# A change to a kernel

A Trainium2 kernel in raw Bass. Each change is traced through the code before it is run; then its result is given, and at the end why.

## The inputs

From the reference program:

~~~python
D_MODEL = 1024
BATCH = 1
SEQ = 256
DEPTH = 1
GRID_W = 64
CTX_LEN = 256
NORM_EPS = 1e-6
N_MOD = 6
NA_HEADS = 16
NA_HEAD_DIM = 64
NA_WIDTH = NA_HEADS * NA_HEAD_DIM
NA_KH = 8
NA_KW = 16
ROPE_BASE = 10000.0
SSD_WIDTH = 2 * D_MODEL
SSD_HEAD_DIM = 64
SSD_HEADS = SSD_WIDTH // SSD_HEAD_DIM
SSD_GROUPS = 4
SSD_STATE = 128
SSD_CONV = 5
SSD_CHUNK = 128
SSD_XBC = SSD_WIDTH + 2 * SSD_GROUPS * SSD_STATE
N_EXPERTS = 16
EXPERT_FF = 2048
EC_CAPACITY_FACTOR = 2
IN_COLS = 3 * NA_WIDTH + SSD_WIDTH + SSD_XBC + 2 * SSD_HEADS + 2 * D_MODEL
DEPTH_2 = 2
HEAD_DIM = 64
A_HEADS = 4
A_VDIM = 2 * HEAD_DIM
B_HEADS = 8
B_BRANCHES = ((128, 1), (512, 4), (2048, 16))
B_BLOCK = 128
C_HEADS = 16
C_Q_RANK = 384
C_KV_RANK = 256
C_NOPE = 64
C_ROPE = 32
C_VDIM = 64
C_SCALE = (C_NOPE + C_ROPE) ** -0.5
IDX_HEADS = 8
IDX_DIM = 64
IDX_ROPE = 32
TOPK_MAX = 256
Q_BLOCK = 128
D_FF = 4 * D_MODEL
PLE_DIM = 256
ROPE_THETA = 10000.0
EPS = 1e-6
N_EVEN = (DEPTH_2 + 1) // 2
F32 = jnp.float32
def setup_inputs(seed=0):
    out = dict(first_inputs(seed))
    for name, value in second_inputs(seed + 1).items():
        if name != "x":
            out[name + "_2"] = value
    return out
def setup_inputs(seed=0):
    import zlib
    import numpy as np
    out = dict(_drawn_inputs(seed))
    spreads = {}
    factors = {'norm_post_ffn': 3.268,
     'na_rpb': 7.136,
     'ssd_d_skip': 4.442,
     'g_cq_2': 2.743,
     'g_ckv_2': 5.435}
    for name, (base, spread) in spreads.items():
        noise = np.random.default_rng([zlib.crc32(name.encode()), seed]).standard_normal(out[name].shape)
        drawn = base * np.exp(spread * noise) if base else spread * noise
        out[name] = jnp.asarray(drawn.astype(out[name].dtype))
    for name, factor in factors.items():
        out[name] = (out[name] * factor).astype(out[name].dtype)
    return out
~~~

## The kernel

This version passes the check below. Parts that the changes do not touch are left out, as marked.

~~~python
from contextlib import ExitStack
import numpy as np
import concourse.bass as bass
from concourse import mybir
F32 = mybir.dt.float32
F32R = mybir.dt.float32r
ALU = mybir.AluOpType
ACT = mybir.ActivationFunctionType
AX = mybir.AxisListType
P = 128
L = 256
TT = L // P
D = 1024
KT = D // P
# ... lines 15 to 18 left out
SLOT = 4096
WORK = 29120
NA_HEADS, GRID_W, NA_KH, NA_KW = 16, 64, 8, 16
SSD_W, SSD_HEADS, SSD_G, SSD_N, CONV = 2048, 32, 4, 128, 5
GB = SSD_W // SSD_G // P
# ... lines 24 to 33 left out
ADA_FIRST, ADA_SET = 4, 4
# ... lines 35 to 97 left out
def layouts(v):
# ... lines 99 to 125 left out
    dr = r[None, :] - r[:, None] + NA_KH - 1
    dc = np.clip(w[None, :] - w[:, None] + NA_KW - 1, 0, 2 * NA_KW - 2)
    bias = np.where(ok[None], a["na_rpb"][0][:, dr, dc], f(NEG)).astype(f)
# ... lines 129 to 139 left out
    for n, kt in (("gate", 2), ("up", 2), ("down", 4)):
        w = a["w_exp_" + n][0]
        out["w_e" + n] = w.reshape(NE, 4, kt, P, w.shape[2]).transpose(0, 1, 3, 2, 4).reshape(NE, 4, P, SLOT)
# ... lines 143 to 163 left out
def build(nc, d, out):
    es = ExitStack()
    with es:
# ... lines 167 to 172 left out
        ring = sb("ring", [P, SLOTS, SLOT])
        ring_parts = nc.alloc_sbuf_tensor_at("ring_parts", [P, SLOTS, SLOT], F32R, offset=ring_at)
        work_at = next_byte()
        work = sb("work", [P, WORK])
# ... lines 177 to 199 left out
        bank = [es.enter_context(nc.psum_tensor(f"bank{i}", [P, 512], F32)) for i in range(8)]
# ... lines 201 to 203 left out
        tab_na = work[:, WORK - 8 * L:WORK - 4 * L].rearrange("p (i l) -> p i l", l=L)
# ... lines 205 to 210 left out
        class Region:
            def __init__(self, at=0, end=WORK):
                self.at, self.end = at, end
            def take(self, *dims):
                n = int(np.prod(dims))
                v = work[:, self.at:self.at + n]
                self.at += n
                assert self.at <= self.end, self.at
                if len(dims) == 1:
                    return v
                names = "abcde"[:len(dims)]
                return v.rearrange(f"p ({' '.join(names)}) -> p {' '.join(names)}", **dict(zip(names, dims)))
        aside_in, pcol_in, ctx_in = sem("aside_in"), sem("pcol_in"), sem("ctx_in")
# ... lines 224 to 260 left out
            enter_stage(eng, who)
        ADA_AFTER = {"q0": (), "k0": (4, 5), "v0": (6, 7), "q1": (), "k1": (8, 9), "v1": (10, 11)}
        GROUP, groups = {}, 0
        for name, n in ([(f"{t}{h}", 4) for h in (0, 1) for t in "qkv"] + [("dt", 1)]
                        + [(f"{t}{g}", n) for g in range(SSD_G) for t, n in (("xs", 4), ("bc", 2), ("z", 4))]
                        + [("gates", 16), ("na", 8), ("ssd", 8)]
                        + [("aq", 4), ("ak", 4), ("av", 2), ("bq", 4), ("bk", 4), ("bv", 2), ("up0", 32), ("ple0", 4)]
                        + [("cin", 4), ("qi", 8), ("uk", 8), ("uv", 4), ("uq", 16), ("up1", 32), ("ple1", 5)]):
            GROUP[name] = groups
            groups += n
        CHUNK, chunks, NAME_OF = {}, [], {}
        used = [0]
        SPLIT = []
        def chunk(name, src, kt, n, released=None, split=False):
            if released is None:
                used[0] += 1
                released = (chunk_used, used[0])
            CHUNK[name] = len(chunks)
            NAME_OF[len(chunks)] = name
            chunks.append((src, kt, n, released))
# ... lines 281 to 287 stand in the diff
        def shape_of(name):
            return ASIDE[name][2:4] if name in ASIDE else chunks[CHUNK[name]][1:3]
        def wait_loaded(eng, name):
            if name in ASIDE:
                eng.wait_ge(aside_in, ASIDE_IN + 16 * (ASIDE[name][0] + 1))
            else:
                eng.wait_ge(slot_full[CHUNK[name] % SLOTS], slot_count(CHUNK[name]))
        def ada_chunk(i):
            chunk(f"ada{i}", d["w_ada"][0, i], KT, 512, (ada_ready, i + 1))
        for i in range(ADA_FIRST):
            ada_chunk(i)
        def feature_chunks(name, w, first, n, group):
            for u in range(n):
                chunk(f"{name}_{u}", w[0, first + u], KT, 256, (gemm_ready, group + 2 * u + 2), f"{name}_{u}" != "aq_0")
        def token_chunks(name, w, h, group_end):
            for u in range(2):
                chunk(f"{name}_{u}", w[u, h], 4, 512, (gemm_ready, group_end) if u else None, True)
        def narrow_chunk(name, src, n, group_end):
            chunk(name, src, KT, n, (gemm_ready, group_end), True)
        for h in (0, 1):
            for i, t in enumerate("qkv"):
# ... lines 309 to 320 left out
        feature_chunks("gates", d["w_in_g"], 0, 8, GROUP["gates"])
# ... lines 322 to 366 left out
        for i, n in enumerate(("aq", "ak", "av", "bq", "bk", "bv")):
# ... lines 368 to 387 left out
        def halves_of(name, memory):
            kt, n = shape_of(name)
            if name in ASIDE:
                return [m[:, 0:kt * n] for m in asides[ASIDE[name][4]][memory is ring_parts]]
            return [memory[:, CHUNK[name] % SLOTS, i * SLOT // 2:i * SLOT // 2 + kt * n] for i in range(2)]
# ... lines 393 to 426 left out
        def feat_groups(pe, name, blocks, rows, t0, t1, first, n_groups, ready=None):
# ... lines 428 to 504 left out
        hn = work[:, 0:KT * L].rearrange("p (k l) -> p k l", k=KT)
        xnm = work[:, KT * L:KT * L + TT * D].rearrange("p (t n) -> p t n", t=TT)
# ... lines 507 to 509 left out
        def root_of_rows(act, halves, junk, c, done, squared=None, first=0, scale=1.0, between=None):
            link = stepper(act, act_step)
            for h, (ready, n, src) in enumerate(halves):
# ... lines 513 to 688 left out
        c_whole = work[:, AFTER_H:AFTER_H + KT * L].rearrange("p (k l) -> p k l", k=KT)
# ... lines 690 to 718 left out
        def ada_act(act):
            act.dma_start(x_early, d["x"].rearrange("(t p) n -> p t n", p=P)).then_inc(x_in, 16)
            act.wait_ge(aside_in, 32)
# ... lines 722 to 758 left out
        def ada_set(pe, i, b, row=0):
            wait_chunk(pe, f"ada{i}")
            w = slot(f"ada{i}")
            left = 2 * (ADA_SET - 1 - row)
            for k in range(KT):
                j = k % 4
                last = pe.matmul(b[32 * j:32 * j + 32, :], sT[:, k, left:left + 32], w[:, k, :], start=k < 4 and row == 0, stop=k >= 4,
# ... lines 766 to 776 left out
        def ada_pe(pe):
            pe.wait_ge(sT_ready, 1)
            ada_set(pe, 0, bank[0], 0).then_inc(ada_ready, 1)
            pe.wait_ge(aside_in, 32)
# ... lines 781 to 789 left out
        def ada_dve(dve):
# ... lines 791 to 793 left out
            dve.wait_ge(aside_in, 32)
# ... lines 795 to 856 left out
        ROPE0 = WORK - 4 * L
        raw = work[:, ROPE0:ROPE0 + 2 * L].rearrange("p (i l) -> p i l", i=2)
        rp = work[:, ROPE0 + 2 * L:WORK].rearrange("p (i l) -> p i l", i=2)
# ... lines 860 to 894 left out
        def rope_dve(dve, cos, sin, outs):
# ... lines 896 to 904 left out
            for i, (dst, p0, p1) in enumerate(outs):
# ... lines 906 to 953 left out
        def att_dve(dve, A, after, lam_of=None, between={}):
# ... lines 955 to 1018 left out
        def head_values(A, v, PT, heads, causal, first, store, banks=(4, 5)):
# ... lines 1020 to 1333 left out
        zs = r3.take(GB, L)
# ... lines 1335 to 1337 left out
        conv = r3.take(5, 2, L)
        convC = r3.take(L)
        bst = r3.take(TT, P)
        xdt = r3.take(2, TT, GB * P)
        xw = r3.take(2, TT, GB * P)
        h0 = r3.take(2, GB * P)
        yoff = r3.take(TT, GB * P)
        yo2 = r3.take(GB * P)
# ... lines 1346 to 1353 left out
        sp = work[:, dt_at:dt_at + 6 * 256].rearrange("p (i t h) -> p i t h", i=6, t=4)
# ... lines 1355 to 1358 left out
        nega = work[:, q_at:q_at + 64]
# ... lines 1360 to 1365 left out
        (pad_zero, conv_done, conv_silu, xt_ready, xt_done, xw_done, h0_ready, h0_done, yoff_ready, yoff_done, cb_ready,
         cb_done, seg_lowered, seg_exp, seg_done, y_ready, y_gated, y_sq, y_tot, y_std, y_norm) = (sem(n) for n in (
             "pad_zero", "conv_done", "conv_silu", "xt_ready", "xt_done", "xw_done", "h0_ready", "h0_done", "yoff_ready",
             "yoff_done", "cb_ready", "cb_done", "seg_lowered", "seg_exp", "seg_done", "y_ready", "y_gated", "y_sq",
             "y_tot", "y_std", "y_norm"))
        abc_in = [sem(f"abc_in{i}") for i in range(2)]
        XB = GB + 2
        MORE = 2
        SPARE_END = AFTER_N + (MORE + 1) * SLOT
        r4 = Region(AFTER_Y)
        r4.take(GATES_AT - AFTER_Y)
        assert r4.at == GATES_AT
        gT = r4.take(16, L)
        SPARE_AT = (AFTER_N + MORE * SLOT, SPARE_END)
        assert r4.at <= SPARE_END
# ... lines 1381 to 1395 left out
        def conv_of(b):
            return conv[:, b] if b < 5 else convC.unsqueeze(1)
        def x_block(pe, g, b):
            name, i, t1 = ((f"xs{g}", b, 2 * L), (f"b{g}", 0, 2 * L), (f"c{g}", 0, L))[max(0, b - GB + 1)]
# ... lines 1400 to 1415 left out
        def dt_sums(pe):
            pe.wait_ge(dt_ready, 1)
            F, B = slice(0, 32), slice(32, 64)
            def total(col, terms):
                for i, (m, tile, cols) in enumerate(terms):
# ... lines 1421 to 1436 left out
        def dt_exp_act(act):
            act.activation(nega, heads[:, 0:64], ACT.Exp).then_inc(dt_table, 1)
            act.wait_ge(dt_rest, 1)
            act.activation(sp[:, 2], sp[:, 1], ACT.Exp).then_inc(dt_table, 1)
        def dt_log_act(act):
            act.wait_ge(dt_rest, 2)
            act.activation(sp[:, 4], sp[:, 3], ACT.Ln).then_inc(dt_table, 1)
# ... lines 1444 to 1449 left out
        dt_x, dt_na, dt_e, dt_u, dt_ln, dt_t = (sp[:, i] for i in range(6))
# ... lines 1451 to 1489 left out
        def ssd_pool(pool):
# ... lines 1491 to 1498 left out
            pool.wait_ge(y_ready, GB * SSD_G)
            grow_pool_in(pool, 0, gdiag4)
            pool.dma_start(masks[:, :, :], d["masks"]).then_inc(tab_in, 16)
            pool.wait_ge(gemm_ready, GROUP["gates"] + GATES)
            pool.dma_start(tab, d["tab"][:, 4:8, :]).then_inc(tab_in, 16)
        GATES = 16
        def pair_product(pe, g, blk):
            nb = GB * g + blk
            o = bank[4 + blk % 2]
            pe.wait_ge(yoff_done, g + 1)
            if blk >= 2:
                pe.wait_ge(y_gated, nb - 1)
# ... lines 1511 to 1514 left out
            for dr in range(2):
                for s, c0, c1, l0 in TILES_OF[dr]:
                    for side in range(2):
                        r = 2 * blk + side
                        last = pe.matmul(o[64 * side:64 * side + 64, l0:l0 + (c1 - c0) * P], xdt[:, dr, s, r * HD:(r + 1) * HD],
                                         decays(GH * g + r)[:, c0:c1, :], start=False, stop=True, skip_group_check=True)
            last.then_inc(y_ready, 1)
        def squares_bank(g):
            return bank[4 if g < SSD_G - 1 else 6]
        def squares_sum(pe, g, blocks):
            for blk in blocks:
                pe.wait_ge(y_sq, GB * g + blk + 1)
                pe.matmul(squares_bank(g)[:, 0:L], ones, ysq[:, blk % 2, :], start=blk == 0, stop=blk == GB - 1).then_inc(y_tot, 1)
        def ssd_pe(pe):
            def turn(g, i):
                n = 5 * g + i
                pe.wait_ge(conv_silu, XB * g + (GB + 1 if i == 4 else GB))
                if i >= 2:
                    pe.wait_ge(xt_done, n - 1)
                elif g:
                    pe.wait_ge(yoff_done, g)
                for b in range(GB if i < 4 else TT):
                    src = conv[:, b, i // 2, (i % 2) * P:(i % 2 + 1) * P] if i < 4 else conv[:, 4, 1, b * P:(b + 1) * P]
                    last = pe.transpose(bank[6 + i % 2][:, b * P:(b + 1) * P], src, ident)
# ... lines 1539 to 1553 stand in the diff
                    last.then_inc(h0_ready, 1)
            def carried(g):
                if g:
# ... lines 1557 to 1562 stand in the diff
                feat_groups(pe, f"z{g}", b, hT, 0, L, GROUP[f"z{g}"] + b, 1)
            def gates(i):
                feat_groups(pe, "gates", i, hT, 0, L, GROUP["gates"] + i, 1)
            for g in range(SSD_G):
                if g:
                    x_block(pe, g, 0)
                    states(g - 1)
                    x_block(pe, g, 1)
                    carried(g - 1)
                x_block(pe, g, 2)
                if g == 0:
                    dt_sums(pe)
                for i in range(3):
                    x_block(pe, g, 3 + i)
                    if g:
                        pair_product(pe, g - 1, i)
                    elif i == 0:
                        dt_turn(pe)
                gate_block(g, 0)
                gate_block(g, 1)
                if g:
                    pair_product(pe, g - 1, 3)
                turn(g, 0)
                turn(g, 1)
                gate_block(g, 2)
                if g:
                    pe.wait_ge(y_gated, GB * g - 1)
                    squares_sum(pe, g - 1, (0, 1))
                turn(g, 2)
                gate_block(g, 3)
                turn(g, 3)
                if g:
                    squares_sum(pe, g - 1, (2, 3))
                turn(g, 4)
                scores(g)
            g = SSD_G - 1
            gates(0)
# ... lines 1600 to 1608 stand in the diff
            gates(11)
            squares_sum(pe, g, (2, 3))
            for i in range(12, GATES):
                gates(i)
        def ssd_act(act):
            def bring_sums(n):
                act.dma_start(abc[:, n % 2], sums[:, n, :].partition_broadcast(P)).then_inc(abc_in[n % 2], 16)
            def lower_decay(n):
                act.wait_ge(abc_in[n % 2], 16 * (n // 2 + 1))
                if n >= EMS:
                    act.wait_ge(y_ready, (n - EMS) // 2 + 1)
                e = decays(n)
                for dr in range(2):
                    for s, c0, c1, l0 in TILES_OF[dr]:
                        last = act.activation(e[:, c0:c1, :].rearrange("p c l -> p (c l)"), abc[:, n % 2, dr, l0:l0 + (c1 - c0) * P],
                                              ACT.Relu, bias=acs_at[:, s, 32 * dr + n:32 * dr + n + 1], scale=-1.0)
                last.then_inc(seg_lowered, 1)
            def raise_decay(n):
                act.wait_ge(seg_lowered, n + 1)
                if n + 2 < SSD_HEADS:
# ... lines 1629 to 1652 left out
            def gate(g, b):
                n = GROUP[f"z{g}"] + b
                act.wait_ge(gemm_ready, n + 1)
                if g:
                    act.wait_ge(y_gated, GB * (g - 1) + b + 1)
                act.activation(zs[:, b, :], bank[n % 4][:, 0:L], ACT.Silu).then_inc(gemm_freed, 1)
            def take_b_rows(g):
                act.wait_ge(xt_ready, 5 * g + 5)
                act.wait_ge(xt_done, 5 * g + 4)
                act.copy(bst, bank[6][:, 0:2 * P].rearrange("p (t n) -> p t n", t=TT)).then_inc(xt_done, 1)
            def take_states(g):
                for dr in range(2):
                    act.wait_ge(h0_ready, 2 * g + dr + 1)
                    act.copy(h0[:, dr, :], bank[6 + dr][:, :]).then_inc(h0_done, 1)
            def squares(g, blocks):
                for blk in blocks:
                    nb = GB * g + blk
                    act.wait_ge(y_gated, nb + 1)
# ... lines 1671 to 1673 left out
            def root(g):
                act.wait_ge(y_tot, GB * g + GB)
                if g:
                    act.wait_ge(y_norm, GB * g)
                act.activation(rstd, squares_bank(g)[:, 0:L], ACT.Sqrt, bias=epsc[:, :], scale=1.0 / (GB * P)).then_inc(y_std, 1)
            def take_gate(i):
                n = GROUP["gates"] + i
# ... lines 1681 to 1750 left out
            for blk in range(GB):
# ... lines 1752 to 1761 left out
            act.wait_ge(y_ready, GB * SSD_G)
# ... lines 1763 to 1765 left out
        def ssd_dve(dve):
# ... lines 1767 to 1784 left out
            def gate_heads(g, blk):
                nb = GB * g + blk
                dve.wait_ge(y_ready, nb + 1)
                dve.tensor_tensor(yT[:, nb, :], bank[4 + blk % 2][:, 0:L], zs[:, blk, :], ALU.mult).then_inc(y_gated, 1)
# ... lines 1789 to 1795 left out
            def normalise(g):
                dve.wait_ge(y_std, g + 1)
                link(dve.reciprocal(rstd, rstd))
                for nb in range(GB * g, GB * g + GB):
                    dve.scalar_tensor_tensor(yT[:, nb, :], yT[:, nb, :], pc("ssd_norm", nb), rstd, ALU.mult, ALU.mult).then_inc(y_norm, 1)
            def weight(g, i):
                dve.wait_ge(xt_ready, 5 * g + i + 1)
                src = per_head(bank[6 + i % 2][:, :])
                if i < 2:
                    if g and i == 0:
                        dve.wait_ge(y_ready, GB * g)
                    elif i == 0:
                        dve.wait_ge(sums_out, 16)
                    link(dve.tensor_tensor(per_head(yoff[:, i, :]), src,
                                           spread(heads[:, SKIP0 + GH * g:SKIP0 + GH * g + GH]), ALU.mult))
                for dr in range(2):
                    h = slice(32 * dr + GH * g, 32 * dr + GH * g + GH)
                    if i < 2:
                        ins = dve.tensor_tensor(per_head(xdt[:, dr, i, :]), src, spread(dtv[:, i, h]), ALU.mult)
                        if dr == 0:
                            link(ins)
                    else:
                        ins = dve.tensor_tensor(per_head(xw[:, dr, i - 2, :]), src, spread(wctx[:, i - 2, h]), ALU.mult)
                        ins.then_inc(xw_done, 1)
                if i >= 2:
                    dve.wait_ge(xw_done, 4 * g + 2 * (i - 1))
                    ins = dve.drain()
                ins.then_inc(xt_done, 1)
            def mask_scores(g):
# ... lines 1825 to 1831 stand in the diff
                link(dve.tensor_tensor(cbm[:, 2, :], cb[:, L + P:2 * L], le, ALU.mult))
                link(dve.tensor_tensor(cbm[:, 3, :], cb[:, 0:P], ge, ALU.mult))
                link(dve.tensor_copy(cbm[:, 4, :], cb[:, L:L + P]))
                dve.tensor_tensor(cbm[:, 5, :], cb[:, L + P:2 * L], ge, ALU.mult).then_inc(cb_done, 1)
            def add_carried(g):
                for dr in range(2):
                    for t in range(TT):
                        dve.wait_ge(yoff_ready, 4 * g + 2 * dr + t + 1)
                        w = spread(eacs[:, t, 32 * dr + GH * g:32 * dr + GH * g + GH])
                        link(dve.tensor_tensor(per_head(yo2), per_head(bank[4 + 2 * t + dr][:, :]), w, ALU.mult))
                        ins = dve.tensor_tensor(yoff[:, t, :], yoff[:, t, :], yo2, ALU.add)
                        if dr == 0 or t == 0:
                            link(ins)
                ins.then_inc(yoff_done, 1)
                dve.wait_ge(yoff_done, g + 1)
            dt_dve(dve)
            split_lower(dve, "b0")
            convolve(0, 0)
            convolve(0, 1)
            sums_dve(dve)
# ... lines 1852 to 1939 left out
        def merge_act(act):
            act.dma_start(xres, d["x"].rearrange("(t p) n -> p t n", p=P)).then_inc(x_in, 16)
            act.wait_ge(gemm_freed, GROUP["gates"] + GATES)
            act.activation(gT[:, 0:8, :], gT[:, 0:8, :], ACT.Sigmoid).then_inc(o_gates_y_rounded, 1)
            for i in range(2):
                h = slice(8 * i, 8 * i + 8)
                act.wait_ge(y_norm, 8 * i + 8)
                act.copy(yT_hi[:, h, :], yT[:, h, :]).then_inc(o_gates_y_rounded, 1)
            act.activation(gT[:, 8:16, :], gT[:, 8:16, :], ACT.Sigmoid).then_inc(o_gates_y_rounded, 1)
            for name in MERGE_UNITS:
                split_upper(act, name)
            for t in range(TT):
                post_act(act, MERGE, rows_ready, [ROWS["out"] + j + 1 for j in range(4)], tmp4, t)
                norm_act(act, MERGE, t)
                if t == 0:
                    round_rows(act, 0)
        def turned_row(dve, t, j):
            dve.wait_ge(turn_ready, 4 * MERGE + 2 * t + j + 1)
            dve.tensor_copy(hn[:, 4 * j:4 * j + 4, t * P:(t + 1) * P], bank[2 * t + j][:, :].rearrange("p (k q) -> p k q", k=4)).then_inc(row_turned, 1)
        def merge_dve(dve):
            link = stepper(dve, dve_step)
# ... lines 1961 to 1975 stand in the diff
            dve.wait_ge(o_gates_y_rounded, 5)
            for i in range(8):
                n = GROUP["ssd"] + i
                dve.wait_ge(gemm_ready, n + 1)
                dve.tensor_tensor(ut[:, i % 2, :], bank[n % 4][:, 0:L], gT[:, 8 + i, :], ALU.mult).then_inc(gemm_freed, 1)
                dve.wait_ge(gemm_freed, n + 1)
                link(dve.tensor_tensor(uT[:, i, :], uT[:, i, :], ut[:, i % 2, :], ALU.add))
                link(dve.tensor_copy(uT_hi[:, i, :], uT[:, i, :]))
                dve.tensor_tensor(uT_lo[:, i, :], uT[:, i, :], uT_hi[:, i, :], ALU.subtract).then_inc(merged, 1)
                if i % 2:
                    split_next()
                    split_next()
            for name in merge_splits:
                split_lower(dve, name)
            dve.wait_ge(merged, 8)
            dve.wait_ge(x_in, 32)
            for h in range(2):
                gained(dve, MERGE, tmp4, 0, h)
            residual(dve, MERGE, tmp4, 0)
            norm_dve(dve, MERGE, 0)
            gained(dve, MERGE, tmp4, 1, 0)
            for j in range(2):
                turned_row(dve, 0, j)
            route_lower(dve, 0)
            gained(dve, MERGE, tmp4, 1, 1)
            residual(dve, MERGE, tmp4, 1)
        MORE_AT = AFTER_N
        pick5 = parts_in_work("pick5", [P, TT, NE, CAP], 0)
        r5 = Region(SPARE_AT[0])
        tmp5 = work[:, r5.at:r5.at + 4 * 512].rearrange("p (j n) -> p j n", j=4)
        pick_g = r5.take(NE, 4, CAP)
        xgT = r5.take(NE, KT, CAP)
        assert SPARE_AT[0] + SLOT == r5.at - NE // 2 * KT * CAP == SPARE_END
        PgT = r5.take(NE, L)
        assert SPARE_AT[1] + NE // 2 * KT * CAP + SLOT == r5.at
        SPARE_AT = SPARE_AT[0], r5.at - SLOT
        xg = r5.take(2, KT, CAP)
# ... lines 2013 to 2020 stand in the diff
        xn_hi, xn_lo = parts_in_work("xn_hi", [P, TT, D], r5.at), parts_in_work("xn_lo", [P, TT, D], KT * L)
        sg = work[:, KT * L - 2 * 512:KT * L].rearrange("p (i n) -> p i n", i=2)
# ... lines 2023 to 2028 stand in the diff
             "gather_ready", "gather_read", "pgt_ready", "pgt_done", "pgate_done", "pg_zeroed", "xn_rounded", "xn_split"))
        (expert_used, gate_ready, up_ready, down_ready, xg_staged, pg_staged, gate_acted, hid_done, hid_turned, hid_copied,
         yo_done, scattered) = (sem(n) for n in (
             "expert_used", "gate_ready", "up_ready", "down_ready", "xg_staged", "pg_staged", "gate_acted", "hid_done",
             "hid_turned", "hid_copied", "yo_done", "scattered"))
        def route_exp(act, t):
            act.wait_ge(aff_max, t + 1)
            act.activation(aff[:, t, :], (bank[0][:, 0:NE], aff[:, 1, :])[t], ACT.Exp, bias=small[:, 26 + t:27 + t],
                           accum_out=small[:, 28 + t:29 + t]).then_inc(aff_exp, 1)
        def round_rows(act, t):
            act.wait_ge(norm_done, 4 * NORMED.index(MERGE) + 2 * t + 2)
            act.copy(xn_hi[:, t, :], xnm[:, t, :]).then_inc(xn_rounded, 1)
        def round_row(act, h):
            cols = slice(512 * h, 512 * h + 512)
            act.wait_ge(norm_done, 4 * NORMED.index(MERGE) + 2 + h + 1)
            act.copy(xn_hi[:, 1, cols], xnm[:, 1, cols]).then_inc(xn_rounded, 1)
        def route_lower(dve, t):
            dve.wait_ge(xn_rounded, t + 1)
            dve.wait_ge(turn_ready, 4 * MERGE + 2 * t + 2)
# ... lines 2048 to 2058 left out
        def turned_gates_act(act):
            for g in range(8):
                act.wait_ge(pgt_ready, g + 1)
                act.copy(PgT.rearrange("p e l -> p (e l)")[:, 512 * g:512 * g + 512], bank[g % 2][:, :]).then_inc(pgt_done, 1)
        def route_pe(pe):
            logits_shift(pe)
            turn_tile(pe, MERGE, 1)
            logits(pe, 1)
            pe.wait_ge(aff_done, 2)
            for t in range(TT):
                last = pe.transpose(bank[2][0:NE, t * P:(t + 1) * P], aff[:, t, :], ident)
            last.then_inc(aff_code_turned, 1)
            grow_pe(pe, 1, gdiag4)
            pe.wait_ge(pg_zeroed, 1)
            for j in (2, 3):
                pe.matmul(bank[4 + j][:, :], pg[:, 0, 0, 0:P], pg[:, 0].rearrange("p h l -> p (h l)"), start=True, stop=False, skip_group_check=True)
            for i in range(2):
                pe.wait_ge(place_pick_ready, i + 1)
                for t in range(TT):
# ... lines 2078 to 2084 stand in the diff
            for k in range(first, last):
                n, b = KT * half + k, bank[2 + k % 2][:, 0:HALF * CAP]
                if n >= 2:
                    pe.wait_ge(gather_read, n - 1)
                for t in range(TT):
                    if k == 0:
                        pe.wait_ge(place_pick_ready, 2 * half + t + 3)
                        pe.wait_ge(xn_split, 2 * t + 1)
                    pe.matmul(b, xn_hi[:, t, k * P:(k + 1) * P], pick5[:, t, experts], start=t == 0, stop=False)
                    done = pe.matmul(b, xn_lo[:, t, k * P:(k + 1) * P], pick5[:, t, experts], start=False, stop=t == TT - 1)
                done.then_inc(gather_ready, 1)
        def gathered(dve, half):
            for k in range(KT):
                dve.wait_ge(gather_ready, KT * half + k + 1)
                dve.tensor_scalar(xgT[:, HALF * (1 - half):HALF * (2 - half), k, :],
                                  bank[2 + k % 2][:, 0:HALF * CAP].rearrange("p (e c) -> p e c", e=HALF),
                                  mul2[:, k:k + 1], mod[:, 24 + k:25 + k], ALU.mult, ALU.add).then_inc(gather_read, 1)
        def turn_gates(pe):
            for g in range(8):
                if g >= 2:
# ... lines 2105 to 2125 left out
        def route_dve(dve):
# ... lines 2127 to 2149 left out
            link(dve.tensor_copy(affT[0:NE, :], bank[2][0:NE, 0:L]))
            src = affT
            for r in range(CAP // 8):
                link(dve.max(top[0:NE, r, :], src[0:NE, :]))
                link(dve.match_replace(left[0:NE, :], top[0:NE, r, :], src[0:NE, :], -1.0))
                src = left
            dve.tensor_scalar(place[0:NE, 0, :], left[0:NE, :], -1.0, None, ALU.is_equal).then_inc(place_pick_ready, 1)
# ... lines 2157 to 2176 left out
        more = work[:, MORE_AT:MORE_AT + MORE * SLOT].rearrange("p (s n) -> p s n", s=MORE)
        spare = [work[:, at:at + SLOT] for at in SPARE_AT]
# ... lines 2179 to 2181 left out
        assert 12 % PLACES == 0 and EXPERT_KEPT == 12 // PLACES * SLOTS
# ... lines 2183 to 2187 left out
            return FIRST_PLACE[:k].count(FIRST_PLACE[k]) if first else k // PLACES
        def expert_place(s):
            return (None, s) if s < MORE else ((FE + s - MORE) % SLOTS, None)
        def expert_full(first, k):
            if first and k in SPARE_CHUNKS:
                return spare_full[SPARE_CHUNKS.index(k)]
            s = place_of(first, k)
            r, m = expert_place(s)
            rounds = round_of(first, k) + (first and s < MORE)
            if r is None:
                return more_full[m], 16 * (rounds + 1)
            return slot_full[r], slot_count(FE + s - MORE) + 16 * rounds
        def expert_wait(pe, e, k):
            first = type(e) is int and e == 0
            full, n = expert_full(first, k)
            pe.wait_ge(full, n if first else e * (16 * (12 // PLACES)) + n)
        def expert_memory(first, k):
            if first and k in SPARE_CHUNKS:
                return spare[SPARE_CHUNKS.index(k)]
            r, m = expert_place(place_of(first, k))
# ... lines 2208 to 2213 stand in the diff
            if not first:
                pe.wait_ge(xg_staged, e + 1)
            for which, ready in ((0, gate_ready), (1, up_ready)):
                if which == 0:
                    pe.wait_ge(gate_acted, e + 1)
                else:
                    pe.wait_ge(hid_done, e + 1)
                for c in range(4):
                    k = 4 * which + c
                    expert_wait(pe, e, k)
                    if first and which == 0:
                        pe.wait_ge(gather_read, 2 * c + 2)
                    w = expert_slot(first, k, 2)
                    for k2 in range(2):
                        for n in range(4):
                            last = pe.matmul(bank[which][32 * n:32 * n + 32, :], rows[:, 2 * c + k2, :],
                                             w[:, k2, 512 * n:512 * n + 512], start=c == 0 and k2 == 0,
# ... lines 2231 to 2237 stand in the diff
            pe.wait_ge(hid_done, e + 2)
            for b in range(4):
                last = pe.transpose(bank[2][:, b * P:(b + 1) * P], hid[:, e2, b * P:(b + 1) * P], ident)
            last.then_inc(hid_turned, 1)
            pe.wait_ge(hid_copied, e + 1)
            pe.wait_ge(yo_done, e + 1)
# ... lines 2244 to 2250 stand in the diff
                if n == 3 and is_last(e):
                    pe.wait_ge(aside_in, ASIDE_IN)
                    for b in range(2):
                        for half in range(2):
                            down(n, b, half)
                    expert_wait(pe, e, k)
                    for half in range(2):
                        for b in (2, 3):
# ... lines 2259 to 2264 stand in the diff
                        last = down(n, b, half)
                last.then_inc(expert_used if n < 3 else down_ready, 1)
                if first and n == 1:
                    turn_gates(pe)
            pe.wait_ge(yo_done, e + 2)
            if first:
                pe.wait_ge(pgt_done, 8)
                pe.wait_ge(grow_in, 4)
            pe.wait_ge(pg_staged, 2 * e + 2)
            for t in range(TT):
                for half in range(2):
                    if is_last(e) and t == 0 and half == 1:
                        pe.wait_ge(yo_done, e + 3)
                    rows = slice(64 * half, 64 * half + 64)
                    pe.matmul(bank[4 + 2 * t + half][:, :], pg[rows, e2, half, t * P:(t + 1) * P], yo[rows, e2, :],
                              start=first and t == 0, stop=False, skip_group_check=True).then_inc(scattered, 1)
        def experts_pe(pe):
            for e in range(2):
                expert_pe(pe, e, e)
# ... lines 2284 to 2363 left out
        for i in range(3):
            places = [HID + 8 * L * i, HID + DFF // P * L + 8 * L * i]
            asides.append(([work[:, at:at + 8 * L] for at in places],
                           [parts_in_work(f"aside{i}{j}", [P, 8 * L], at) for j, at in enumerate(places)]))
# ... lines 2368 to 2371 left out
        square_junk = work[:, rm.at:rm.at + 512]
        SQUARE_CHUNKS = 4, 5, 6, 7
        assert rm.at + KT * L <= WORK - 2 * L - TT * D
# ... lines 2375 to 2378 left out
        PLE_AT = WORK - 2 * L - TT * D
        rm = Region(PLE_AT)
        ppl = rm.take(TT, D)
        pT = work[:, WORK - 2 * L:WORK].rearrange("p (k l) -> p k l", k=2)
# ... lines 2383 to 2730 left out
        def ab_att_pe(pe):
# ... lines 2732 to 2805 left out
            ahead = {s: [(values_of_b, piece)] for piece, s in enumerate(VALUE_STEPS)}
            for s, i, k in PLE_STEPS:
                ahead[s] = [(ple_piece, pe, 0, i, k)]
            ahead[12] = [(turn_a,)]
            for i, s in enumerate(ROW_STEPS):
                ahead.setdefault(s, []).append((out_rows, i // 4, i // 2 % 2, 0, i % 2))
            for s in range(STEPS + 2):
                if s < STEPS:
                    scores(s)
                for piece, *which in ahead.get(s, ()):
# ... lines 2816 to 2829 left out
        VALUE_STEPS = 0, 1, 2, 3, 4, 5, 6, 8
# ... lines 2831 to 2942 left out
        assert r9.at >= AFTER_N + KT * L
        latT_hi, latT_lo = (parts_in_work(n, [P, 5, L], r9.at + 5 * L * i) for i, n in enumerate(("latT_hi", "latT_lo")))
        oTc = work[:, r9.at:r9.at + KT * L].rearrange("p (k l) -> p k l", k=KT)
# ... lines 2946 to 2959 left out
        assert r9.at <= PLE_AT
# ... lines 2961 to 2969 left out
        o_hi, o_lo = (parts_in_work(n, [P, KT, L], k_c_at + KT * L * i) for i, n in enumerate(("o_hi", "o_lo")))
# ... lines 2971 to 3117 left out
        def c_act(act):
# ... lines 3119 to 3130 left out
            for i, (c, t) in enumerate(((1, 0), (0, 0), (0, 1), (1, 1))):
# ... lines 3132 to 3281 left out
        def _(sp):
            sp.dma_start(cc, d["cc"]).then_inc(aside_in, 16)
            sp.dma_start(ident, d["cst"][:, 0:P]).then_inc(aside_in, 16)
            def load(c):
                src, kt, n, _ = chunks[c]
                if c >= SLOTS and chunks[c - SLOTS] is not None:
                    sp.wait_ge(*chunks[c - SLOTS][3])
                sp.dma_start(ring[:, c % SLOTS, 0:kt * n], src).then_inc(slot_full[c % SLOTS], 16)
            for c in range(FE):
                load(c)
                if c == ADA_FIRST - 1:
                    sp.dma_start(pcol[:, :], d["pcol"]).then_inc(pcol_in, 16)
                elif c == CHUNK["q0_0"]:
                    sp.dma_start(ctx, d["ctx"].rearrange("(t p) n -> p t n", p=P)).then_inc(ctx_in, 16)
                    sp.dma_start(cst[:, P:NCST], d["cst"][:, P:NCST]).then_inc(tables_in, 16)
                elif c == CHUNK["q0_1"]:
                    sp.dma_start(tab_na, d["tab"][:, 0:4, :]).then_inc(tables_in, 16)
                    sp.dma_start(heads[:, :], d["heads"].partition_broadcast(P).rearrange("q o n -> q (o n)")).then_inc(tables_in, 16)
                    sp.dma_start(tokt[:, :, :, :], d["tokt"]).then_inc(tables_in, 16)
                    sp.dma_start(router[:, :, :], d["w_router"].rearrange("(t p) n -> p t n", p=P)).then_inc(tables_in, 16)
            def expert_sources(e):
                for w in ("w_egate", "w_eup", "w_edown"):
                    for c in range(4):
                        yield d[w][bass.ds(e, 1), c].rearrange("e p n -> p (e n)")
            def expert_left(k, e):
                which, c = k // 4, k % 4
                if c == 3:
                    return (gate_ready, up_ready, down_ready)[which], e + 1
                return expert_used, e * 9 + (3 * which + c + 1)
# ... lines 3311 to 3320 stand in the diff
                    sp.wait_ge(*chunks[FE - SLOTS + FIRST_PLACE[k] - MORE][3])
                    bring(k)
                sp.wait_ge(x_done, 4 * MERGE + 4)
                sp.wait_ge(grow_ready, 4)
                bring(5)
                for k in range(8, 12):
                    sp.wait_ge(*expert_left((0, 1, 3, 4)[k - 8], 0))
                    bring(k)
            def load_expert(e):
                for k, src in enumerate(expert_sources(e)):
                    if k >= PLACES:
                        sp.wait_ge(*expert_left(k - PLACES, e))
                    else:
                        sp.wait_ge(*expert_left(12 - PLACES + k, e - 1))
                    if k == 11 and is_last(e):
                        place = expert_memory(False, k)
                        sp.dma_start(place[:, 0:SLOT // 2], src[:, 0:SLOT // 2]).then_inc(aside_in, 16)
                        sp.dma_start(place[:, SLOT // 2:SLOT], src[:, SLOT // 2:SLOT]).then_inc(expert_full(False, k)[0], 16)
                    else:
                        sp.dma_start(expert_memory(False, k), src).then_inc(expert_full(False, k)[0], 16)
            load_first_expert()
            with sp.Fori(1, LAST) as e:
# ... lines 3343 to 3345 left out
            for c in range(after, len(chunks)):
                if c < after + SLOTS:
                    sp.wait_ge(*expert_left(12 - SLOTS + c - after, NE - 1))
                load(c)
                for i, src, kt, n, place, after_chunk, released in ASIDE.values():
                    if c == CHUNK[after_chunk]:
                        sp.wait_ge(*chunks[CHUNK[released]][3])
                        sp.wait_ge(aside_in, ASIDE_IN + 16 * i)
                        sp.dma_start(asides[place][0][0][:, 0:kt * n], src).then_inc(aside_in, 16)
                for l, name, (done, n) in ((0, "av_0", (hn_made, 4 * (EXPERTS - 1) + 4)), (1, "qi_1", (turn_ready, 4 * PLE + 4))):
                    if c == CHUNK[name]:
                        sp.wait_ge(done, n)
                        sp.dma_start(work[:, KT * L:KT * L + TT * D], d["w_ple_proj"][l, 0, 0]).then_inc(tables_in, 16)
            for t, h, done in ((0, slice(0, D), 2), (1, slice(0, 512), 3), (1, slice(512, 768), 4), (1, slice(768, D), 5)):
                sp.wait_ge(x_done, 4 * 7 + done)
                sp.dma_start(out[0, t * P:(t + 1) * P, h], xres[:, t, h]).then_inc(out_in, 16)
            sp.wait_ge(out_in, 64)
# ... lines 3363 to 3469 left out
~~~

## The check

Each version is built for the chip and then run in the instruction-level simulator with its race detector on. The run must end, and the outputs must be finite and agree with the reference within bounds. A version can fail by a data race, a semaphore race, a deadlock, NaN or inf, wrong values, a read of memory that it has not written, or a refusal by the build. The simulator fills memory that was never written with NaN and refuses most reads of bytes that still belong to an earlier tile.

## Change 1, to the kernel above

~~~diff
--- before.py
+++ after.py
@@ -281,7 +281,7 @@
             if split:
                 assert kt * n <= SLOT // 2
                 SPLIT.append(name)
-        ASIDE, ASIDE_IN = {}, 48
+        ASIDE, ASIDE_IN = {}, 64
         def chunk_aside(name, src, kt, n, place, after, released):
             ASIDE[name] = (len(ASIDE), src, kt, n, place, after, released)
             SPLIT.append(name)
@@ -1539,15 +1539,14 @@
                 last.then_inc(xt_ready, 1)
             def scores(g):
                 pe.wait_ge(conv_silu, XB * g + XB)
-                pe.wait_ge(xt_done, 5 * g + 4)
+                if g:
+                    pe.wait_ge(y_gated, GB * g)
                 for s in range(TT):
-                    last = pe.matmul(bank[7][:, s * L:(s + 1) * L], conv[:, 4, 0, s * P:(s + 1) * P], convC, start=True, stop=True)
+                    last = pe.matmul(bank[5][:, s * L:(s + 1) * L], conv[:, 4, 0, s * P:(s + 1) * P], convC, start=True, stop=True)
                 last.then_inc(cb_ready, 1)
             def states(g):
                 pe.wait_ge(xt_done, 5 * g + 5)
                 for dr in range(2):
-                    if dr == 1:
-                        pe.wait_ge(cb_done, g + 1)
                     for t in range(TT):
                         pe.wait_ge(xw_done, 4 * g + 2 * t + dr + 1)
                         last = pe.matmul(bank[6 + dr][:, :], bst[:, t, :], xw[:, dr, t, :], start=t == 0, stop=t == TT - 1)
@@ -1557,6 +1556,8 @@
                     pe.wait_ge(y_std, g)
                 for dr in range(2):
                     pe.wait_ge(h0_done, 2 * g + dr + 1)
+                    if dr == 1:
+                        pe.wait_ge(cb_done, g + 1)
                     for t in range(TT):
                         pe.matmul(bank[4 + 2 * t + dr][:, :], convC[:, t * P:(t + 1) * P], h0[:, dr, :], start=True, stop=True).then_inc(yoff_ready, 1)
             def gate_block(g, b):
@@ -1600,9 +1601,11 @@
             states(g)
             gates(1)
             carried(g)
-            for blk in range(GB):
-                gates(2 * blk + 2)
-                gates(2 * blk + 3)
+            n = 2
+            for blk, ahead in enumerate((3, 2, 2, 1)):
+                for i in range(ahead):
+                    gates(n + i)
+                n += ahead
                 pair_product(pe, g, blk)
             gates(10)
             squares_sum(pe, g, (0, 1))
@@ -1825,7 +1828,7 @@
                 dve.wait_ge(cb_ready, g + 1)
                 if g:
                     dve.wait_ge(seg_done, GH * g)
-                cb = bank[7]
+                cb = bank[5]
                 le, ge = cm("le"), cm("ge")
                 link(dve.tensor_tensor(cbm[:, 0, :], cb[:, 0:P], le, ALU.mult))
                 link(dve.tensor_copy(cbm[:, 1, :], cb[:, P:L]))
@@ -1961,15 +1964,18 @@
             merge_splits = iter(MERGE_UNITS)
             def split_next():
                 split_lower(dve, next(merge_splits))
-            for i in range(2):
+            def lower_y(i):
                 h = slice(8 * i, 8 * i + 8)
                 dve.wait_ge(o_gates_y_rounded, i + 3)
                 dve.tensor_tensor(yT_lo[:, h, :], yT[:, h, :], yT_hi[:, h, :], ALU.subtract).then_inc(o_y_made, 1)
+            lower_y(0)
             dve.wait_ge(o_gates_y_rounded, 2)
             for i in range(8):
                 n = GROUP["na"] + i
                 dve.wait_ge(gemm_ready, n + 1)
                 dve.tensor_tensor(uT[:, i, :], bank[n % 4][:, 0:L], gT[:, i, :], ALU.mult).then_inc(gemm_freed, 1)
+                if i == 1:
+                    lower_y(1)
                 if i % 2:
                     split_next()
             grow_out(dve.tensor_copy, dve, 0)
@@ -2013,8 +2019,7 @@
         pg = r5.take(2, 2, L)
         assert r5.at >= GDIAG_AT + KT * P
         aff = r5.take(TT, NE)
-        affT = r5.take(L)
-        left = r5.take(L)
+        affT, left = (work[:, KT * L - i * L:KT * L - (i - 1) * L] for i in (2, 1))
         top = r5.take(4, 8)
         place = r5.take(3, L)
         code = r5.take(TT, NE)
@@ -2023,6 +2028,9 @@
         hid = r5.take(2, 512)
         hidT = r5.take(2, 512)
         yo = r5.take(2, 512)
+        FIRST_DOWN_AT = WORK - SLOT // 4
+        assert r5.at <= FIRST_DOWN_AT
+        first_down = work[:, FIRST_DOWN_AT:WORK]
         (logits_ready, aff_max, aff_exp, aff_done, aff_code_turned, place_pick_ready, gather_ready, gather_read,
          pgt_ready, pgt_done, pgate_done, pg_zeroed, xn_rounded, xn_split) = (sem(n) for n in (
              "logits_ready", "aff_max", "aff_exp", "aff_done", "aff_code_turned", "place_pick_ready",
@@ -2078,7 +2086,7 @@
                     c = NE * t
                     last = pe.transpose(bank[(1, 3)[i]][:, c:c + NE], place[0:NE, 2 * i, t * P:(t + 1) * P], ident[0:NE, 0:NE])
                 last.then_inc(aff_code_turned, 1)
-            gather(pe, 0, 0, 2)
+            gather(pe, 0, 0, 3)
         HALF = NE // 2
         def gather(pe, half, first, last):
             experts = slice(HALF * half, HALF * half + HALF)
@@ -2208,6 +2216,9 @@
             return more[:, m, :] if r is None else ring[:, r, :]
         def expert_slot(first, k, kt):
             return expert_memory(first, k).rearrange("p (t n) -> p t n", t=kt)
+        FIRST_DOWN_IN = 64
+        def down_rows(first, n, b):
+            return first_down if first and n == 0 and b == 0 else expert_slot(first, 8 + n, 4)[:, b, :]
         def expert_pe(pe, e, e2):
             first = type(e) is int and e == 0
             rows = xgT[:, HALF] if first else xg[:, e2]
@@ -2231,7 +2242,7 @@
                                              stop=c == 3 and k2 == 1, tile_position=(0, 32 * n))
                     last.then_inc(expert_used if c < 3 else ready, 1)
                     if first and k < 3:
-                        gather(pe, 0, 2 + 2 * k, 4 + 2 * k)
+                        gather(pe, 0, 3 + 2 * k, min(5 + 2 * k, KT))
                     if first and k == 7:
                         gather(pe, 1, 0, KT)
                         pe.wait_ge(gather_read, 2 * KT)
@@ -2244,7 +2255,7 @@
             def down(n, b, half):
                 q = 2 * half + b % 2
                 return pe.matmul(bank[3][32 * q:32 * q + 32, :], hidT[:, e2, b * P + 32 * n:b * P + 32 * n + 32],
-                                 expert_slot(first, 8 + n, 4)[:, b, 512 * half:512 * half + 512], start=n == 0 and b < 2,
+                                 down_rows(first, n, b)[:, 512 * half:512 * half + 512], start=n == 0 and b < 2,
                                  stop=n == 3 and b >= 2, tile_position=(0, 32 * q))
             for n in range(4):
                 k = 8 + n
@@ -2259,6 +2270,8 @@
                             last = down(n, b, half)
                         last.then_inc(down_ready, 1)
                     continue
+                if first and n == 0:
+                    pe.wait_ge(aside_in, FIRST_DOWN_IN)
                 expert_wait(pe, e, k)
                 for b in range(4):
                     for half in range(2):
@@ -3311,10 +3324,12 @@
             def load_first_expert():
                 sources = list(expert_sources(0))
                 def bring(k):
-                    sp.dma_start(expert_memory(True, k), sources[k]).then_inc(expert_full(True, k)[0], 16)
+                    start = SLOT // 4 if k == 8 else 0
+                    sp.dma_start(expert_memory(True, k)[:, start:SLOT], sources[k][:, start:SLOT]).then_inc(expert_full(True, k)[0], 16)
                 sp.wait_ge(gemm_ready, GROUP["ssd"] + 8)
                 bring(6)
                 bring(7)
+                sp.dma_start(first_down, sources[8][:, 0:SLOT // 4]).then_inc(aside_in, 16)
                 sp.wait_ge(gemm_freed, GROUP["ssd"] + 8)
                 bring(2)
                 for k in (0, 1, 3, 4):
~~~

### Trace

1. The hunks in order.
- `ASIDE_IN` goes from 48 to 64 (semaphore `aside_in`).
- `scores` moves from bank 7 to bank 5, and its wait becomes `y_gated`, taken for g > 0 only.
- `states` loses the `cb_done` wait.
- `carried` gains that wait before dr = 1.
- The final gates are ordered 3, 2, 2, 1 ahead of the four pair products.
- `mask_scores` reads bank 5.
- `merge_dve` runs `lower_y(1)` after na step 1.
- `affT` and `left` leave r5 for `work[KT*L-2L : KT*L]`.
- `first_down` is a new 1024-column buffer at the end of `work`, with an assert on `r5.at`.
- `gather(pe, 0, 0, 3)` replaces 0 to 2.
- `FIRST_DOWN_IN = 64` and `down_rows` are new.
- The per-chunk gather ranges change.
- `down` reads through `down_rows`.
- PE gains a wait on `aside_in`.
- `bring(8)` loads only columns 1024 to 4095, and a new DMA fills `first_down`, incrementing `aside_in` by 16.

2. What is the total of `aside_in` in the passing code? `sp.dma_start(cc, ...)` gives 16 and `ident` gives 32, which agrees with the waits `aside_in, 32` in the ada code. The next printed increment is the last expert's k == 11 first half, giving 48. PE waits for that half with `pe.wait_ge(aside_in, ASIDE_IN)`, with `ASIDE_IN` 48. The first aside load then waits for `ASIDE_IN + 16 * 0` and brings 64, and `wait_loaded` asks for 64. These numbers leave no place for an unseen earlier increment: one more would let the wait at 48 pass before the half had landed.

3. What is the total after the change? cc gives 16, ident 32, `first_down` 48 and the last expert's half 64. `ASIDE_IN` = 64 therefore suits the half and every aside after it: aside 0 waits for 64 and ends at 80. The `first_down` load, though, is complete at 48.

4. Which value does PE ask for before the first down product? `if first and n == 0: pe.wait_ge(aside_in, FIRST_DOWN_IN)` with `FIRST_DOWN_IN = 64`. The semaphore stands at 48 there. The question is whether the fourth increment can arrive without PE moving on. It comes from `load_expert` under `k == 11 and is_last(e)`. SP reaches that after `load_first_expert()`, `sp.Fori(1, LAST)` and the last expert.

5. Following SP: in `load_first_expert`, k = 8 to 11 wait on `expert_left` of (0, 1, 3, 4) for expert 0, which PE's gate and up products satisfy (`expert_used` up to 4 and `gate_ready`). SP then enters `load_expert(1)`, where the early chunks wait on `expert_left(12 - PLACES + k, 0)`. The last of these, k = PLACES - 1, is `expert_left(11, 0)`, that is `down_ready >= 1`. `down_ready` is incremented by PE only after n = 3 of the first expert. PE stands before n = 0 of that expert. SP therefore cannot get past expert 1, and the last expert's half is never issued. PE waits for SP and SP waits for PE: a cycle on every schedule.

6. Is an earlier fault visible? Scores in bank 5 at g > 0: the last writer is `pair_product(g - 1, 3)`, whose reader is `gate_heads`, which raises `y_gated` to GB*g. The new wait asks for exactly that. For g = 0, `turn(0, 2)` has already waited for `xt_done` 1, so DVE has passed `weight(0, 0)`, which waits for `sums_out`. Any dt work that DVE had in bank 5 precedes that, although those lines are left out.

7. Bank 7 in `states`, dr = 1: its previous content is turn 3, read by `weight(g, 3)`. `xt_done >= 5g + 5` covers it, since `take_b_rows` waits for 5g + 4 first. Bank 5 in `carried` dr = 1 is rewritten only after `cb_done >= g + 1`, so the mask reads are finished. Banks 4 and 6 in dr = 0 hold no scores; `h0_done` covers bank 6. The moved wait is in the right place.

8. Gate order: 2 + 3 + 2 + 2 + 1 = 10, so `gates(10)` follows with indices 2 to 9 each issued once. `gates(4)` now precedes `pair_product(g, 0)` and needs the bank of gate 0 freed. ScalarE's order of `take_gate` is in lines that are left out, so whether it holds back is not settled here.

9. `lower_y(1)` waits for `o_gates_y_rounded` 4 between na products. ScalarE's increments there need `y_norm`, not the na products. The na products' PSUM banks stay held meanwhile, but nothing in ScalarE's printed sequence up to its fourth `o_gates_y_rounded` increment depends on them. The second half is made before the ssd group.

10. Gather ranges: 0 to 3, then (3, 5), (5, 7), (7, 8). The gate product c asks for `gather_read` of 2c + 2 = 2, 4, 6, 8, and 3, 5, 7, 8 blocks are issued before these. Gather k = 2 waits for `gather_read` 1, and DVE's `gathered` needs only `gather_ready`. It closes.

11. `down_rows`: with kt = 4 a row is 4096 / 4 = 1024 columns, so b = 0 is columns 0 to 1023, the part `bring(8)` skips. Shapes agree and both halves of 512 fit. `affT` and `left` take `work[1536:2048]`; `pick5` takes TT*NE*CAP = 2*16*32 = 1024 columns from 0, so they do not meet. Those columns were the last of `hn`, and the logits product that reads `hn` finishes before `aff` exists.

12. `first_down` occupies `work[WORK-1024:WORK]`, and SP orders its write after `gemm_ready` of the ssd group. Who else holds these columns then is in left-out lines, as is whether `r5.at` stays under the assert; r5 gave up 512 columns. Neither can be decided from what is printed.

13. Weighing: the count in steps 3 to 5 is certain on all schedules. The first expert's PE waits for 64 while only 48 can be reached before it proceeds. The left-out owners of `work`'s end and ScalarE's gate order are merely possible faults. The forecast is a hang in the first expert, at the down product.

Verdict before the run: it deadlocks (chance of passing: 3 in 100).

### Result

The version deadlocked.

~~~text
DeadlockException: Deadlock detected!
simulate(): machine quiescent with 29 timeline(s) still parked — deadlock:
  core 0 I-10635: parked on SemWait { wait: SyncWait { sync_type: semaphore, id: 212, ant_name: Some("pgt_ready"), wait_mode: sem_ge_imm, wait_value: Some(1), wait_reg: None }, receive_overhead_ns: 8 }
  core 0 I-13351: parked on SemWait { wait: SyncWait { sync_type: semaphore, id: 213, ant_name: Some("pgt_done"), wait_mode: sem_ge_imm, wait_value: Some(1), wait_reg: None }, receive_overhead_ns: 11 }
  core 0 I-15377: parked on SemWait { wait: SyncWait { sync_type: semaphore, id: 212, ant_name: Some("pgt_ready"), wait_mode: sem_ge_imm, wait_value: Some(1), wait_reg: None }, receive_overhead_ns: 35 }
[cut]
~~~

## Trying a fix

Steps 3 to 5 found it: `FIRST_DOWN_IN = 64` asks for one increment too many. The printed waits, on `pgt_ready` and `pgt_done` for 1, are downstream, since `turn_gates` follows n == 1; PE's line is likely in the cut. The count must be 48; `ASIDE_IN = 64` stays.

~~~diff
--- before.py
+++ after.py
@@ -2217,5 +2217,5 @@
         def expert_slot(first, k, kt):
             return expert_memory(first, k).rearrange("p (t n) -> p t n", t=kt)
-        FIRST_DOWN_IN = 64
+        FIRST_DOWN_IN = 48
         def down_rows(first, n, b):
             return first_down if first and n == 0 and b == 0 else expert_slot(first, 8 + n, 4)[:, b, :]
~~~

At 48 the increments of `cc`, `ident` and `first_down` are all counted, and the last expert's half comes only after PE has passed this wait, so it cannot fill the count early. The same total still serves `ASIDE_IN` and the asides. The space assert held in the build. What remains is a fault behind the hang, such as a later user of the end of `work` that stands in left-out lines; this looks unlikely. Chance of passing: 88 in 100.

The patched version passed the check.

The run confirms that the first expert's wait is met at 48 and that no other fault shows under this check; the patched version was not run on a chip. The patch cures the fault. It adds no order beyond the `first_down` load that this wait has to cover, and gives up no part of the change. `ASIDE_IN` stays at 64, so no second place needs mending. Hunks were not run singly.

## Why change 1 failed

The deciding rule is that a wait needs a count reachable without the waiter moving on; it comes from the code's own order of increments. Before the change, all rows of chunk 8 came through `expert_wait`, on the semaphore that `expert_full` names, and `aside_in` was not asked for in the first expert. A chip would hang too (not run): the Trainium skill's page on debugging hangs names unsatisfiable semaphore waits as a cause.

The trace in hindsight. The verdict before the run was right. Steps 3, 4 and 5 decide the case and hold.

Step 2 inferred, from the wait at `ASIDE_IN` 48, that no left-out line adds an earlier increment; the pass at 48 agrees with that. Steps 6, 8 and 12 rested partly on left-out lines: early dt work in bank 5, ScalarE's gate order, and the owners of the end of `work` with the `r5.at` assert.

The patched version leaves all of those as they were and passes, so none shows as a fault under this check. The assert also held, since the failing version was built and simulated.

To carry over. When a new load joins a semaphore that is counted cumulatively, list its increments in the issuing queue's order and give each wait the total reached at its own load. That total shows that the load has landed only if each later increment is ordered after the wait or after the increments that it counts. A wait set one increment too high deadlocks if the next increment depends on the waiter.
